# A change to a kernel

A Trainium2 kernel in Tile. Each change is traced through the code before it is run; then its result is given, and at the end why.

## The inputs

From the reference program:

~~~python
D_MODEL = 1024
BATCH = 1
SEQ = 2048
DEPTH = 1
CHUNK = 64
N_MIXERS = 2
N_RWKV = (DEPTH + N_MIXERS - 1) // N_MIXERS
N_GLA = DEPTH // N_MIXERS
D_FF = 4 * D_MODEL
NORM_EPS = 1e-5
RWKV_HEAD = 64
RWKV_HEADS = D_MODEL // RWKV_HEAD
N_SHIFT_MIX = 6
DECAY_LORA = max(32, int(round(1.8 * D_MODEL ** 0.5 / 32)) * 32)
A_LORA = max(32, int(round(1.8 * D_MODEL ** 0.5 / 32)) * 32)
GATE_LORA = max(32, int(round(0.6 * D_MODEL ** 0.8 / 32)) * 32)
GN_EPS = 1e-5 * RWKV_HEAD
GLA_HEADS = 4
GLA_QK = D_MODEL // 2
GLA_V = D_MODEL
GLA_DK = GLA_QK // GLA_HEADS
GLA_DV = GLA_V // GLA_HEADS
GLA_GATE_LORA = 16
GLA_GATE_NORMALIZER = 16.0
GLA_IN = 2 * GLA_QK + 2 * GLA_V + GLA_GATE_LORA
kernel_name = "rwkv7_gla_interleaved_hybrid"
_drawn_inputs = setup_inputs
def setup_inputs(seed: int = 0) -> dict:
    key = jax.random.key(seed)
    ks = jax.random.split(key, 32)
    f32 = jnp.float32
    def nrm(k, shape, scale):
        return jax.random.normal(k, shape, f32) * scale
    D = D_MODEL
    return {
        "x": nrm(ks[0], (BATCH, SEQ, D), 1.0),
        "norm_mix_g": 1.0 + nrm(ks[1], (DEPTH, D), 0.02),
        "norm_ffn_g": 1.0 + nrm(ks[2], (DEPTH, D), 0.02),
        "mlp_up": nrm(ks[3], (DEPTH, D, D_FF), D ** -0.5),
        "mlp_down": nrm(ks[4], (DEPTH, D_FF, D), D_FF ** -0.5),
        "rwkv_mu": jax.random.uniform(ks[5], (N_RWKV, N_SHIFT_MIX, D), f32),
        "rwkv_w_rkv": nrm(ks[6], (N_RWKV, 3, D, D), D ** -0.5),
        "rwkv_w0": nrm(ks[7], (N_RWKV, D), 1.0),
        "rwkv_w1": nrm(ks[8], (N_RWKV, D, DECAY_LORA), D ** -0.5),
        "rwkv_w2": nrm(ks[9], (N_RWKV, DECAY_LORA, D), 0.1 * DECAY_LORA ** -0.5),
        "rwkv_a0": nrm(ks[10], (N_RWKV, D), 0.1),
        "rwkv_a1": nrm(ks[11], (N_RWKV, D, A_LORA), D ** -0.5),
        "rwkv_a2": nrm(ks[12], (N_RWKV, A_LORA, D), 0.1 * A_LORA ** -0.5),
        "rwkv_g1": nrm(ks[13], (N_RWKV, D, GATE_LORA), D ** -0.5),
        "rwkv_g2": nrm(ks[14], (N_RWKV, GATE_LORA, D), GATE_LORA ** -0.5),
        "rwkv_k_k": 0.85 + nrm(ks[15], (N_RWKV, D), 0.02),
        "rwkv_k_a": 1.0 + nrm(ks[16], (N_RWKV, D), 0.02),
        "rwkv_r_k": nrm(ks[17], (N_RWKV, RWKV_HEADS, RWKV_HEAD), 0.1),
        "rwkv_lnx_w": 1.0 + nrm(ks[18], (N_RWKV, D), 0.02),
        "rwkv_lnx_b": nrm(ks[19], (N_RWKV, D), 0.02),
        "rwkv_w_o": nrm(ks[20], (N_RWKV, D, D), D ** -0.5),
        "gla_w_in": nrm(ks[21], (N_GLA, D, GLA_IN), D ** -0.5),
        "gla_w_gk2": nrm(ks[22], (N_GLA, GLA_GATE_LORA, GLA_QK), GLA_GATE_LORA ** -0.5),
        "gla_b_gk2": nrm(ks[23], (N_GLA, GLA_QK), 0.1),
        "gla_gnorm_g": 1.0 + nrm(ks[24], (N_GLA, GLA_DV), 0.02),
        "gla_w_o": nrm(ks[25], (N_GLA, GLA_V, D), GLA_V ** -0.5),
        "final_g": 1.0 + nrm(ks[26], (D,), 0.02),
    }
def setup_inputs(seed=0):
    import zlib
    import numpy as np
    out = dict(_drawn_inputs(seed))
    spreads = {}
    factors = {'norm_ffn_g': 9.527,
     'rwkv_w1': 8.0,
     'rwkv_w2': 8.0,
     'rwkv_k_k': 200.0,
     'rwkv_k_a': 5.045,
     'rwkv_lnx_w': 43.894,
     'rwkv_lnx_b': 40.767,
     'final_g': 22.292}
    for name, (base, spread) in spreads.items():
        noise = np.random.default_rng([zlib.crc32(name.encode()), seed]).standard_normal(out[name].shape)
        drawn = base * np.exp(spread * noise) if base else spread * noise
        out[name] = __import__('jax').numpy.asarray(drawn.astype(out[name].dtype))
    for name, factor in factors.items():
        out[name] = (out[name] * factor).astype(out[name].dtype)
    return out
~~~

## The kernel

This version passes the check below. Parts that the changes do not touch are left out, as marked.

~~~python
import math
from contextlib import ExitStack
import concourse.bass as bass
import concourse.tile as tile
from concourse import mybir
from concourse.masks import make_identity
from concourse._compat import with_exitstack
F32 = mybir.dt.float32
F32R = mybir.dt.float32r
AF = mybir.ActivationFunctionType
ALU = mybir.AluOpType
AX = mybir.AxisListType
PSUM = bass.MemoryType.PSUM
DRAM = bass.MemoryType.DRAM
P = 128
T = 2048
D = 1024
KT = D // P
FT = 4 * D // P
NH = 16
TB = 512
NB = T // TB
WIN = 128
NWB = TB // WIN
CH = 32
NC = WIN // CH
KAPPA = math.exp(-0.5)
SHIFT = KAPPA * WIN / 2
NORM_EPS = 1e-5
GN_EPS = 1e-5 * 64
(V_G, V_MR, V_MK, V_MV, V_MW, V_MA, V_MG, V_W0, V_A0, V_KK, V_KA, V_RK, V_FFN, V_FIN) = range(14)
@with_exitstack
def trunk(ctx: ExitStack, tc, xn, xt, vecs, lnw, lnb, wr, wk, wv, w1a1, w2, a2,
          g1m, g1t, g2m, g2t, wo, up, down, outT):
    nc = tc.nc
    const = ctx.enter_context(tc.tile_pool(name="const", bufs=1))
    dram = ctx.enter_context(tc.tile_pool(name="dram", bufs=1, space=DRAM))
    ident = const.tile([P, P], F32, tag="ident", name="ident")
    make_identity(nc, ident)
    id4 = const.tile([P, 32], F32, tag="id4", name="id4")
    for q in range(4):
        nc.gpsimd.tensor_copy(id4[32 * q:32 * q + 32], ident[32 * q:32 * q + 32, 32 * q:32 * q + 32])
    vec = const.tile([P, 14, KT], F32, tag="vec", name="vec")
    nc.sync.dma_start(vec, vecs)
    d_ar = [dram.tile([NWB, P, KT, NC, 64], F32, tag=f"d_ar{i}", name=f"d_ar{i}") for i in range(NB)]
    d_bk = [dram.tile([NWB, P, KT, NC, 64], F32, tag=f"d_bk{i}", name=f"d_bk{i}") for i in range(NB)]
    d_ec = [dram.tile([P, KT, NWB], F32, tag=f"d_ec{i}", name=f"d_ec{i}") for i in range(NB)]
    d_v = [dram.tile([TB, 2, 512], F32, tag=f"d_v{i}", name=f"d_v{i}") for i in range(NB)]
    d_bon = [dram.tile([P, NWB, 16], F32, tag=f"d_bon{i}", name=f"d_bon{i}") for i in range(NB)]
    d_g = [dram.tile([TB, 2, 512], F32, tag=f"d_g{i}", name=f"d_g{i}") for i in range(NB)]
    d_hn = [dram.tile([P, KT, TB + 1], F32, tag=f"d_hn{i}", name=f"d_hn{i}") for i in range(NB)]
    class Env:
        def __init__(self, sb, ps, **k):
            self.sb, self.ps = sb, ps
            self.__dict__.update(k)
    def wload(e, src, name, rows=P, cols=512, dup=False, tag="w", pool=None):
        bufs = e.wb if tag == "w" else 2
        raw = e.sb.tile([P, 512], F32, tag="wraw", name=f"{name}_w", bufs=e.wr)
        if dup:
            nc.sync.dma_start(raw[0:rows, 0:cols], src)
            nc.sync.dma_start(raw[rows:2 * rows, 0:cols], src)
            rows = 2 * rows
        else:
            nc.sync.dma_start(raw[0:rows, 0:cols], src)
        hi = (pool or e.sb).tile([P, 512], F32R, tag=tag + "h", name=f"{name}_wh", bufs=bufs)
        lo = (pool or e.sb).tile([P, 512], F32R, tag=tag + "l", name=f"{name}_wl", bufs=bufs)
        nc.scalar.copy(hi[0:rows, 0:cols], raw[0:rows, 0:cols])
        nc.vector.tensor_tensor(lo[0:rows, 0:cols], raw[0:rows, 0:cols], hi[0:rows, 0:cols], ALU.subtract)
        return hi, lo
    def mm3(out, lhs, rhs, first, last):
        nc.tensor.matmul(out, lhs[0], rhs[0], start=first, stop=False)
        nc.tensor.matmul(out, lhs[0], rhs[1], start=False, stop=False)
        nc.tensor.matmul(out, lhs[1], rhs[0], start=False, stop=last)
    def split(e, src, name):
        hi = e.sb.tile([P, TB], F32R, tag="sh", name=f"{name}h", bufs=e.xb)
        lo = e.sb.tile([P, TB], F32R, tag="sl", name=f"{name}l", bufs=e.xb)
        nc.scalar.copy(hi, src)
        nc.vector.tensor_tensor(lo, src, hi, ALU.subtract)
        return hi, lo
    ommu = const.tile([P, 6, KT], F32, tag="ommu", name="ommu")
    nc.vector.tensor_scalar(out=ommu, in0=vec[:, V_MR:V_MR + 6, :], scalar1=-1.0, scalar2=1.0, op0=ALU.mult, op1=ALU.add)
    def mixed(e, hk, vmu, name, parts=True):
        res = []
        for k in range(KT):
            h = hk(k)
            if parts:
                x32 = e.sb.tile([P, TB], F32, tag="t0", name=f"{name}_{k}", bufs=e.tb)
            elif e.xw:
                x32 = e.sb.tile([P, TB], F32, tag="x32", name=f"{name}_{k}", bufs=e.xw)
            else:
                if k == 0:
                    xall = e.sb.tile([P, KT, TB + 1], F32, tag="hn", name=f"{name}_all")
# ... lines 93 to 97 left out
    def wraw(e, src, name, cols=512):
        w = e.sb.tile([P, 512], F32, tag="wraw", name=name, bufs=e.wr)
        nc.sync.dma_start(w[:, 0:cols], src)
        return w
    def reload_hn(e, i, name):
        def hk(k):
            h = e.sb.tile([P, TB + 1], F32, tag="xs", name=f"{name}{i}_{k}", bufs=e.xs)
            nc.sync.dma_start(h, d_hn[i][:, k, :])
            return h
        return hk
    def v_proj(e, i, hk, parts=True):
        xs_ = mixed(e, hk, V_MV, f"xv{i}", parts)
        for par in range(2):
            pv = [e.ps.tile([P, 512], F32, tag="mm", name=f"pv{i}_{par}_{tt}", bufs=e.mm) for tt in range(NWB)]
# ... lines 112 to 120 left out
            for tt in range(NWB):
                vs = e.sb.tile([P, 512], F32, tag="vs", name=f"vs{i}_{par}_{tt}", bufs=2)
                nc.scalar.copy(vs, pv[tt])
                nc.gpsimd.dma_start(d_v[i][tt * P:tt * P + P, par, :], vs)
    def g_proj(e, i, hk):
        xs_ = mixed(e, hk, V_MG, f"xg{i}", False)
        pt = e.ps.tile([P, TB], F32, tag="mm", name=f"pt{i}", bufs=e.mm)
# ... lines 128 to 132 left out
        ts = e.sb.tile([P, TB], F32, tag="t0", name=f"ts{i}", bufs=e.tb)
        nc.scalar.copy(ts, pt)
        pg = e.ps.tile([P, TB], F32, tag="mm", name=f"pg{i}", bufs=e.mm)
# ... lines 136 to 140 left out
        pt = e.ps.tile([P, TB], F32, tag="mm", name=f"pu{i}", bufs=e.mm)
        nc.tensor.matmul(pt[0:32], id4, ts, start=True, stop=True)
        yield
        s32 = e.sb.tile([P, TB], F32, tag="t0", name=f"sg{i}", bufs=e.tb)
        nc.scalar.activation(s32, pg, AF.Sigmoid)
        G = split(e, s32, f"sg{i}")
        t32 = e.sb.tile([P, TB], F32, tag="t0", name=f"st{i}", bufs=e.tb)
        nc.scalar.activation(t32[0:32], pt[0:32], AF.Sigmoid)
        G3 = e.sb.tile([P, TB], F32R, tag="G3", name=f"G3{i}")
# ... lines 150 to 152 left out
        for par in range(2):
            w = wload(e, g2m[par], f"g2{i}_{par}")
            raw = e.sb.tile([P, 512], F32, tag="wraw", name=f"g2t{i}_{par}", bufs=e.wr)
            for q in range(3):
                nc.sync.dma_start(raw[32 * q:32 * q + 32], g2t[par])
            w3 = e.sb.tile([P, 512], F32R, tag="wh", name=f"g23{i}_{par}", bufs=e.wb)
            nc.scalar.copy(w3[0:96], raw[0:96])
            nc.vector.tensor_tensor(w3[64:96], raw[64:96], w3[64:96], ALU.subtract)
            for tt in range(NWB):
                c = slice(tt * P, tt * P + P)
                pm = e.ps.tile([P, 512], F32, tag="mm", name=f"pm{i}_{par}_{tt}", bufs=e.mm)
                mm3(pm, (G[0][:, c], G[1][:, c]), w, True, False)
                nc.tensor.matmul(pm, G3[0:96, c], w3[0:96], start=False, stop=True)
                gs = e.sb.tile([P, 512], F32, tag="vs", name=f"gs{i}_{par}_{tt}", bufs=2)
# ... lines 167 to 170 left out
    am = pm_.enter_context(tc.tile_pool(name="am", bufs=1, side="right"))
    psm = pm_.enter_context(tc.tile_pool(name="psm", bufs=1, space=PSUM, side="right"))
    ae = pe_.enter_context(tc.tile_pool(name="ae", bufs=1))
    pse = pe_.enter_context(tc.tile_pool(name="pse", bufs=1, space=PSUM))
    e = Env(am, psm, wb=3, wr=3, xb=10, tb=3, mm=4, xw=0, xs=2)
    hn = am.tile([P, KT, TB + 1], F32, tag="hn", name="hn")
    nc.gpsimd.memset(hn[:, :, 0:1], 0.0)
    kappa_b = ae.tile([P, 2], F32, tag="kappa_b", name="kappa_b")
    nc.gpsimd.memset(kappa_b[:, 0:1], SHIFT)
    nc.gpsimd.memset(kappa_b[:, 1:2], -SHIFT)
    half = ae.tile([P, 4, KT], F32, tag="half", name="half")
    for n, v in enumerate((V_KK, V_W0, V_A0, V_KA)):
        nc.vector.tensor_scalar_mul(half[:, n, :], vec[:, v, :], 0.5)
    omka = ae.tile([P, KT], F32, tag="omka", name="omka")
    nc.vector.tensor_scalar(out=omka, in0=half[:, 3, :], scalar1=-1.0, scalar2=1.0, op0=ALU.mult, op1=ALU.add)
    ones = ae.tile([P, WIN], F32, tag="ones", name="ones")
    nc.gpsimd.memset(ones, 1.0)
    selk = ae.tile([P, 2, 32], F32, tag="selk", name="selk")
    nc.gpsimd.memset(selk, 0.0)
    for h in range(2):
        for par in range(2):
            nc.gpsimd.memset(selk[64 * par:64 * par + 64, h, 2 * h + par:2 * h + par + 1], 1.0)
    selb = ae.tile([P, KT, P], F32R, tag="selb", name="selb")
    sel16 = ae.tile([P, 2, KT], F32, tag="sel16", name="sel16")
    selb32 = ae.tile([P, KT, 2, 64], F32, tag="ag", name="selb32")
    nc.gpsimd.memset(selb32, 0.0)
    for m in range(KT):
        for par in range(2):
# ... lines 199 to 205 left out
    cum = ae.tile([P, 4, NWB, WIN + 1], F32, tag="cum", name="cum")
# ... lines 207 to 209 left out
    def head(i):
        t0 = i * TB
        ss = am.tile([P, 2, NWB], F32, tag="ss", name=f"ss{i}")
        for tt in range(NWB):
            for hf in range(2):
                xs = am.tile([P, 512], F32, tag="xs", name=f"xs{i}_{tt}_{hf}", bufs=2)
                nc.sync.dma_start(xs, xn[t0 + tt * P:t0 + tt * P + P, hf * 512:hf * 512 + 512])
                nc.scalar.activation(xs, xs, AF.Square, accum_out=ss[:, hf, tt:tt + 1])
        rs = am.tile([P, NWB], F32, tag="rs", name=f"rs{i}")
# ... lines 219 to 222 left out
        psB = pse.tile([P, TB], F32, tag="bc", name=f"psB{i}", bufs=1)
# ... lines 224 to 228 left out
        for k in range(KT):
            xk = am.tile([P, TB], F32, tag="xs", name=f"xk{i}_{k}", bufs=2)
# ... lines 231 to 233 left out
    def lora(i):
        psL = psm.tile([P, TB], F32, tag="mm", name=f"psL{i}", bufs=e.mm)
        for hf in range(2):
            wl = am.tile([P, 512], F32, tag="wraw", name=f"wl{i}_{hf}", bufs=e.wr)
            nc.sync.dma_start(wl, w1a1[hf])
            ws = am.tile([P, 4, 2, 64], F32, tag="wsc", name=f"ws{i}_{hf}", bufs=1)
            wm = am.tile([P, 512], F32, tag="wsm", name=f"wm{i}_{hf}", bufs=1)
# ... lines 241 to 249 left out
        tw = am.tile([P, TB], F32, tag="t0", name=f"tw{i}", bufs=e.tb)
        TW = ae.tile([P, TB], F32R, tag="TW", name=f"TW{i}", bufs=2)
        TA = ae.tile([P, TB], F32R, tag="TA", name=f"TA{i}", bufs=2)
# ... lines 253 to 258 left out
    RB = 8
    KB = 10
    def r_proj(i, then):
        rr = rks[i][0]
        xs_ = mixed(e, lambda k: hn[:, k, :], V_MR, f"xr{i}")
        for m in range(KT):
            if m == AHEAD:
                then()
            pm = psm.tile([P, TB], F32, tag="mm", name=f"pr{i}_{m}", bufs=e.mm)
# ... lines 268 to 272 left out
            rr.append(ae.tile([P, TB], F32, tag="rr", name=f"rr{i}_{m}", bufs=RB))
            nc.scalar.copy(rr[m], pm)
            yield
    def k_proj(i):
        kr = []
        psN = pse.tile([P, TB], F32, tag="sumn", name=f"psN{i}", bufs=1)
        rks[i] = [[], kr, psN]
        xs_ = mixed(e, lambda k: hn[:, k, :], V_MK, f"xk{i}")
        for m in range(KT):
            pm = psm.tile([P, TB], F32, tag="mm", name=f"pk{i}_{m}", bufs=e.mm)
# ... lines 283 to 287 left out
            kr.append(ae.tile([P, TB], F32, tag="kr", name=f"kr{i}_{m}", bufs=KB))
            nc.scalar.copy(kr[m], pm)
            sq = ae.tile([P, TB], F32, tag="sq", name=f"sq{i}_{m}", bufs=2)
            nc.scalar.activation(sq, pm, AF.Square, scale=vec[:, V_KK, m:m + 1])
            j = m % 4
            nc.tensor.matmul(psN[32 * j:32 * j + 32], selk[:, m // 4, :], sq, start=(m < 4), stop=(m >= 4),
                             skip_group_check=True, tile_position=(0, 32 * j))
            yield
    def epilogue(i):
        rr, kr, psN = rks[i]
        TW, TA = tws[i]
        nn = ae.tile([P, TB], F32, tag="nn", name=f"nn{i}")
# ... lines 300 to 302 left out
        nh = ae.tile([P, TB], F32R, tag="nh", name=f"nh{i}")
        nl = ae.tile([P, TB], F32R, tag="nl", name=f"nl{i}")
        nc.scalar.copy(nh, nn)
        nc.vector.tensor_tensor(nl, nn, nh, ALU.subtract)
        yield
        ec = ae.tile([P, KT, NWB], F32, tag="ec", name=f"ec{i}")
        psO = pse.tile([P, TB], F32, tag="sumo", name=f"psO{i}", bufs=1)
        for hf in range(2):
            w2p = wload(e, w2[hf], f"w2{i}_{hf}", rows=64, dup=True, tag="w2", pool=ae)
            a2p = wload(e, a2[hf], f"a2{i}_{hf}", rows=64, dup=True, tag="w2", pool=ae)
            ag = ae.tile([P, 4, TB], F32, tag="ag", name=f"ag{i}_{hf}")
            for mm in range(4):
                m = hf * 4 + mm
                c = slice(mm * P, mm * P + P)
                pz = pse.tile([P, TB], F32, tag="ez", name=f"pz{i}_{m}", bufs=1)
                nc.tensor.matmul(pz, w2p[0][:, c], TW, start=True, stop=False)
                nc.tensor.matmul(pz, w2p[1][0:64, c], TW[0:64], start=False, stop=True)
                nc.scalar.activation(cum[:, mm, :, 1:WIN + 1], pz.rearrange("p (w t) -> p w t", w=NWB), AF.Tanh,
                                     scale=0.5, bias=half[:, 1, m:m + 1])
                for wd in range(NWB):
                    cv = cum[:, mm, wd, 1:WIN + 1]
                    nc.vector.tensor_tensor_scan(cv, ones, cv, 0.0, ALU.add, ALU.add)
                pq = pse.tile([P, TB], F32, tag="ez", name=f"pq{i}_{m}", bufs=1)
                nc.tensor.matmul(pq, a2p[0][:, c], TA, start=True, stop=False)
                nc.tensor.matmul(pq, a2p[1][64:128, c], TA[64:128], start=False, stop=True)
                nc.scalar.activation(ag[:, mm, :], pq, AF.Tanh, scale=0.5, bias=half[:, 2, m:m + 1])
            yield
            for mm in range(4):
                m = hf * 4 + mm
                ex = ae.tile([P, NWB, WIN + 1], F32, tag="ex", name=f"ex{i}_{m}")
                ei = ae.tile([P, NWB, WIN], F32, tag="ei", name=f"ei{i}_{m}")
                nc.scalar.activation(ex, cum[:, mm], AF.Exp, scale=-KAPPA / 2, bias=kappa_b[:, 0:1])
                nc.scalar.activation(ei, cum[:, mm, :, 1:WIN + 1], AF.Exp, scale=KAPPA / 2, bias=kappa_b[:, 1:2])
                nc.scalar.activation(ec[:, m, :], cum[:, mm, :, WIN], AF.Exp, scale=-KAPPA / 2)
                pn = pse.tile([P, TB], F32, tag="bc", name=f"pn{i}_{m}", bufs=1)
                nc.tensor.matmul(pn, selb[:, m, :], nh, start=True, stop=False)
                nc.tensor.matmul(pn, selb[:, m, :], nl, start=False, stop=True)
                kkn = ae.tile([P, TB], F32, tag="kkn", name=f"kkn{i}_{m}", bufs=1)
                nc.vector.scalar_tensor_tensor(kkn, kr[m], half[:, 0, m:m + 1], pn, ALU.mult, ALU.mult)
                ar = ae.tile([P, NWB, NC, 64], F32, tag="arbk", name=f"ar{i}_{m}", bufs=3)
                bk = ae.tile([P, NWB, NC, 64], F32, tag="arbk", name=f"bk{i}_{m}", bufs=3)
                def v4(t):
                    return t.rearrange("p (w c t) -> p w c t", w=NWB, c=NC)
# ... lines 346 to 349 left out
                nc.vector.tensor_mul(ar[:, :, :, CH:64], v4(rr[m]), exr)
                nc.vector.scalar_tensor_tensor(kkn, ag[:, mm, :], 1.0, kkn, ALU.add, ALU.mult)
                nc.vector.tensor_mul(bk[:, :, :, 0:CH], v4(kkn), eiv)
                km = ae.tile([P, TB], F32, tag="km", name=f"km{i}_{m}", bufs=2)
                nc.scalar.activation(km, ag[:, mm, :], AF.Identity, scale=half[:, 3, m:m + 1], bias=omka[:, m:m + 1])
                nc.vector.tensor_mul(km, km, kr[m])
                nc.vector.tensor_mul(bk[:, :, :, CH:64], v4(km), eiv)
                rk = ae.tile([P, TB], F32, tag="km", name=f"rk{i}_{m}", bufs=2)
# ... lines 358 to 362 left out
                nc.gpsimd.dma_start(d_bk[i][:, :, m].rearrange("w p c z -> p w (c z)"), bk.rearrange("p w c z -> p w (c z)"))
                yield
        nc.gpsimd.dma_start(d_ec[i], ec)
        so = ae.tile([P, TB], F32, tag="nn", name=f"so{i}")
        nc.scalar.copy(so, psO)
        pb = pse.tile([P, NWB, 16], F32, tag="bc", name=f"pb{i}", bufs=1)
        for tt in range(NWB):
            nc.tensor.matmul(pb[:, tt, :], so[:, tt * P:tt * P + P], sel16.rearrange("p a m -> p (a m)"),
                             start=(tt == 0), stop=True, skip_group_check=True)
        bon = ae.tile([P, NWB, 16], F32, tag="bon", name=f"bon{i}")
        nc.vector.tensor_copy(bon, pb)
        nc.gpsimd.dma_start(d_bon[i], bon)
        yield
    def run(g):
        for _ in g:
            pass
    def interleave(main, side, pattern):
        n = iter(pattern)
        for _ in main:
            for _ in range(next(n, 0)):
                next(side, None)
    def ahead(i):
        if i < NB:
            head(i)
            lora(i)
    AHEAD = 2
    PATR = (1, 1, 1, 1, 1, 1, 0, 0)
    PATK = (0, 1, 1, 1, 1, 1, 1, 0)
    PATV = (1, 1, 1, 1, 1, 1, 1, 1, 1, 1, 1, 1, 0, 0, 0, 0)
    def hn_of(k):
        return hn[:, k, :]
# ... lines 394 to 399 left out
    for i in range(NB - 1):
        side = epilogue(i)
        interleave(r_proj(i, lambda: ahead(i + 1)), side, PATR)
        interleave(k_proj(i + 1), side, PATK)
        run(side)
    side = epilogue(NB - 1)
    interleave(r_proj(NB - 1, lambda: None), side, PATR)
    interleave(v_proj(e, NB - 1, hn_of), side, PATV)
    run(side)
    run(g_proj(e, 0, reload_hn(e, 0, "g")))
    pe_.close()
    bq = ctx.enter_context(tc.tile_pool(name="bq", bufs=1))
    psb = ctx.enter_context(tc.tile_pool(name="psb", bufs=1, space=PSUM))
    lnwb = bq.tile([P, D], F32, tag="lnwb", name="lnwb")
    nc.sync.dma_start(lnwb, lnw.to_broadcast((P, D)))
    lnbb = bq.tile([P, D], F32, tag="lnbb", name="lnbb")
    nc.sync.dma_start(lnbb, lnb.to_broadcast((P, D)))
    mask = bq.tile([P, 64], F32, tag="mask", name="mask")
# ... lines 418 to 426 left out
    M = bq.tile([P, 32, 32], F32, tag="M", name="M")
    nc.gpsimd.memset(M, 0.0)
    NS = NC + 1
    suv = [[bq.tile([P, 8, 64], F32, tag=f"suv{a}{b}", name=f"suv{a}{b}") for b in range(2)] for a in range(NS)]
# ... lines 431 to 433 left out
    NLS = 2
    ls = [[bq.tile([P, 8, 64], F32, tag=f"ls{a}{b}", name=f"ls{a}{b}") for b in range(2)] for a in range(NLS)]
# ... lines 436 to 439 left out
    xbd = bq.tile([P, 4, NC, P], F32, tag="xbd", name="xbd")
    nc.gpsimd.memset(xbd, 0.0)
    zts = {}
    EARLY = 10
    class Win:
        pass
    def b_pre(w, r, bp, ps, cfg):
        i, wd = divmod(w, NWB)
        Le = bp.tile([P, 8, NC, 64], F32, tag="Le", name=f"Le{w}", bufs=cfg["l"])
        Lo = bp.tile([P, 8, NC, 64], F32, tag="Lo", name=f"Lo{w}", bufs=cfg["l"])
        bk = bp.tile([P, 8, NC, 64], F32, tag="Bk", name=f"Bk{w}", bufs=cfg["l"])
        ec = bp.tile([P, KT], F32, tag="ecw", name=f"ecw{w}", bufs=cfg["l"])
        bon = bp.tile([P, 16], F32, tag="bonw", name=f"bonw{w}", bufs=cfg["l"])
        nc.gpsimd.memset(Le[64:128], 0.0)
        nc.gpsimd.memset(Lo[0:64], 0.0)
        nc.sync.dma_start(Le[0:64], d_ar[i][wd, 0:64])
        nc.sync.dma_start(Lo[64:128], d_ar[i][wd, 64:128])
        nc.sync.dma_start(bk, d_bk[i][wd])
        nc.sync.dma_start(ec, d_ec[i][:, :, wd])
        nc.sync.dma_start(bon, d_bon[i][:, wd, :])
        sy = bp.tile([P, 8, NC, 32], F32, tag="sys", name=f"sy{w}")
        for c in range(NC):
            sc = ps.tile([P, 8, 64], F32, tag="pre", name=f"sc{w}_{c}", bufs=cfg["pre"])
            for p in range(8):
                nc.tensor.matmul(sc[64:128, p, :], bk[:, p, c, :], Le[:, p, c, :], start=(p == 0), stop=True, skip_group_check=True)
                nc.tensor.matmul(sc[0:64, p, :], bk[:, p, c, :], Lo[:, p, c, :], start=(p == 0), stop=True, skip_group_check=True)
            nc.scalar.copy(sy[0:96, :, c, :], sc[0:96, :, 0:32])
            nc.vector.tensor_tensor(Le[64:128, :, c, :], sc[64:128], mask[64:128].unsqueeze(1).to_broadcast((64, 8, 64)), ALU.mult)
            nc.vector.tensor_tensor(Lo[0:64, :, c, :], sc[0:64], mask[0:64].unsqueeze(1).to_broadcast((64, 8, 64)), ALU.mult)
            yield
        nc.vector.transpose(M[0:96], sy[0:96].rearrange("s p c t -> s t (p c)"))
        nc.gpsimd.affine_select(out=M[0:96], in_=M[0:96], compare_op=ALU.is_gt, fill=0.0, base=0,
                                pattern=[[1, 32], [-1, 32]], channel_multiplier=0)
        tmp = bp.tile([P, 256], F32, tag="tmp", name=f"tmp{w}")
        for s in range(1, 31):
            n = 31 - s
            tv = tmp[0:96, 0:n * s].rearrange("p (t c) -> p t c", c=s)
            nc.vector.tensor_tensor(tv, M[0:96, s + 1:32, s:s + 1].to_broadcast((96, n, s)), M[0:96, s:s + 1, 0:s].to_broadcast((96, n, s)), ALU.mult)
            nc.vector.tensor_tensor(M[0:96, s + 1:32, 0:s], M[0:96, s + 1:32, 0:s], tv, ALU.add)
            if s % 5 == 0:
                yield
        nc.gpsimd.memset(M[0:96].rearrange("p a b -> p (a b)")[:, 0:1024:33], 1.0)
        r.Le, r.Lo, r.bk, r.ec, r.bon = Le, Lo, bk, ec, bon
    def b_inv(w, bp):
        iv = bp.tile([P, 8, NC, 32], F32, tag="sys", name=f"iv{w}")
        nc.vector.transpose(iv[0:96].rearrange("s p c t -> s t (p c)"), M[0:96])
        for q in range(4):
            r = slice(32 * q, 32 * q + 32)
            src = slice(64 * (q // 2), 64 * (q // 2) + 32)
            hq = slice(4 * (q % 2), 4 * (q % 2) + 4)
            (nc.vector.tensor_copy if q % 2 else nc.scalar.copy)(xbd[r, :, :, r], iv[src, hq])
    def b_chain(w, r, bp, ps, cfg):
        i, wd = divmod(w, NWB)
        Le, Lo, bk, ec = r.Le, r.Lo, r.bk, r.ec
        for c in range(NC):
            n = w * NC + c
            S = suv[n % NS]
            Sn = suv[(n + 1) % NS]
            lsc = ls[n % NLS]
            r0 = wd * WIN + c * CH
            nc.sync.dma_start(S[0][96:128], d_v[i][r0:r0 + CH, 0, :].rearrange("t (p v) -> t p v", v=64))
            nc.sync.dma_start(S[1][32:64], d_v[i][r0:r0 + CH, 1, :].rearrange("t (p v) -> t p v", v=64))
            if c % 2 == 0:
                for hf in range(2):
                    pb = ps.tile([P, 4, P], F32, tag="pre", name=f"pb{w}_{c}_{hf}", bufs=cfg["pre"])
                    for k in range(4):
                        nc.tensor.transpose(pb[:, k, :], bk[:, hf * 4 + k, c:c + 2, :].rearrange("d c t -> d (c t)"), ident)
                    for e2 in range(2):
                        src = slice(64 * e2, 64 * e2 + 64)
                        dst = ls[(n + e2) % NLS]
                        nc.scalar.copy(dst[0][64:128, hf * 4:hf * 4 + 4], pb[src, :, 0:64])
                        nc.scalar.copy(dst[1][0:64, hf * 4:hf * 4 + 4], pb[src, :, 64:128])
            pw = ps.tile([P, 4, 64], F32, tag="chain", name=f"pw{w}_{c}", bufs=2)
            for k in range(4):
                for (L, Sx, q, p) in ((Lo, S[1], 0, k), (Lo, S[1], 1, 4 + k), (Le, S[0], 2, k), (Le, S[0], 3, 4 + k)):
                    nc.tensor.matmul(pw[32 * q:32 * q + 32, k, :], L[:, p, c, 0:32], Sx[:, p, :], start=(k == 0), stop=True,
                                     skip_group_check=True, tile_position=(0, 32 * q))
            ws = bp.tile([P, 4, 64], F32, tag="ws", name=f"ws{w}_{c}", bufs=2)
            nc.vector.tensor_copy(ws, pw)
            pu = ps.tile([P, 4, 64], F32, tag="chain", name=f"pu{w}_{c}", bufs=2)
            for k in range(4):
                nc.tensor.matmul(pu[:, k, :], xbd[:, k, c, :], ws[:, k, :], start=(k == 0), stop=True, skip_group_check=True)
            nc.vector.tensor_copy(S[0][64:96, 0:4], pu[64:96])
            nc.vector.tensor_copy(S[0][64:96, 4:8], pu[96:128])
            nc.scalar.copy(S[1][0:32, 0:4], pu[0:32])
            nc.scalar.copy(S[1][0:32, 4:8], pu[32:64])
            pS = ps.tile([P, 8, 64], F32, tag="chain", name=f"pS{w}_{c}", bufs=2)
            for p in range(8):
                nc.tensor.matmul(pS[0:64, p, :], lsc[0][:, p, :], S[0][:, p, :], start=(p == 0), stop=True, skip_group_check=True)
                nc.tensor.matmul(pS[64:128, p, :], lsc[1][:, p, :], S[1][:, p, :], start=(p == 0), stop=True, skip_group_check=True)
            for par in range(2):
                r = slice(64 * par, 64 * par + 64)
                if c == NC - 1:
                    nc.vector.tensor_tensor(Sn[par][r], pS[r], ec[r].unsqueeze(2).to_broadcast((64, 8, 64)), ALU.mult)
                else:
                    nc.scalar.copy(Sn[par][r], pS[r])
            yield
    def b_fin(w, r, bp, ps, cfg):
        i, wd = divmod(w, NWB)
        Le, Lo, bon = r.Le, r.Lo, r.bon
        if wd == 0:
            zts[i] = [(bp if i % 2 else zq).tile([P, 4, TB], F32, tag=f"zh{i % 2}{q}", name=f"zt{i}_{q}") for q in range(2)]
        zt = zts[i]
        for par, L in ((0, Le), (1, Lo)):
            y = ps.tile([P, 8, 64], F32, tag="y", name=f"y{w}_{par}", bufs=cfg["y"])
            for p in range(8):
                for c in range(NC):
                    nc.tensor.matmul(y[32 * c:32 * c + 32, p, :], L[:, p, c, 32:64], suv[(w * NC + c) % NS][par][:, p, :],
                                     start=(p == 0), stop=True, skip_group_check=True, tile_position=(0, 32 * c))
            vb = bp.tile([P, 8, 64], F32, tag="vb", name=f"vb{w}_{par}")
            gb = bp.tile([P, 8, 64], F32, tag="gb", name=f"gb{w}_{par}")
            nc.sync.dma_start(vb, d_v[i][wd * WIN:wd * WIN + WIN, par, :].rearrange("t (h v) -> t h v", v=64))
            nc.sync.dma_start(gb, d_g[i][wd * WIN:wd * WIN + WIN, par, :].rearrange("t (h v) -> t h v", v=64))
            cols = slice(par * 512, par * 512 + 512)
            nc.vector.tensor_tensor(vb, vb, bon[:, par * 8:par * 8 + 8].unsqueeze(2).to_broadcast((P, 8, 64)), ALU.mult)
            nc.vector.tensor_add(vb, vb, lnbb[:, cols].rearrange("p (h v) -> p h v", v=64))
            st = bp.tile([P, 2, 8], F32, tag="st", name=f"st{w}_{par}", bufs=2)
            nc.vector.tensor_reduce(st[:, 0, :], y, AX.X, ALU.add)
            nc.vector.tensor_scalar_mul(st[:, 0, :], st[:, 0, :], 1.0 / 64)
            yc = bp.tile([P, 8, 64], F32, tag="yc", name=f"yc{w}_{par}")
            nc.vector.tensor_tensor(yc, y, st[:, 0, :].unsqueeze(2).to_broadcast((P, 8, 64)), ALU.subtract)
            nc.scalar.activation(y, yc, AF.Square)
            nc.vector.tensor_reduce(st[:, 1, :], y, AX.X, ALU.add)
            nc.vector.tensor_scalar(out=st[:, 1, :], in0=st[:, 1, :], scalar1=1.0 / 64, scalar2=GN_EPS, op0=ALU.mult, op1=ALU.add)
            nc.vector.reciprocal(st[:, 1, :], st[:, 1, :])
            nc.scalar.sqrt(st[:, 1, :], st[:, 1, :])
            nc.vector.tensor_tensor(yc, yc, st[:, 1, :].unsqueeze(2).to_broadcast((P, 8, 64)), ALU.mult)
            nc.vector.tensor_mul(yc, yc, lnwb[:, cols].rearrange("p (h v) -> p h v", v=64))
            nc.vector.tensor_add(yc, yc, vb)
            nc.vector.tensor_mul(yc, yc, gb)
            pz = ps.tile([P, 4, P], F32, tag=cfg["ptag"], name=f"pz{w}_{par}", bufs=cfg["y"])
            ycf = yc.rearrange("p h v -> p (h v)")
            for k in range(4):
                nc.tensor.transpose(pz[:, k, :], ycf[:, k * P:k * P + P], ident)
            nc.scalar.copy(zt[par][:, :, wd * WIN:wd * WIN + WIN], pz)
            yield
    def stage_b(i, bp, ps, cfg):
        w0, w1 = i * NWB, (i + 1) * NWB
        r = Win()
        yield from b_pre(w0, r, bp, ps, cfg)
        b_inv(w0, bp)
        for w in range(w0, w1):
            nxt = Win()
            if w + 1 < w1 and cfg["l"] > 1:
                yield from b_pre(w + 1, nxt, bp, ps, cfg)
            yield from b_chain(w, r, bp, ps, cfg)
            if w + 1 < w1 and cfg["l"] > 1:
                b_inv(w + 1, bp)
            yield from b_fin(w, r, bp, ps, cfg)
            if w + 1 < w1 and cfg["l"] == 1:
                yield from b_pre(w + 1, nxt, bp, ps, cfg)
                b_inv(w + 1, bp)
            r = nxt
    p0 = ExitStack()
    b0 = p0.enter_context(tc.tile_pool(name="b0", bufs=1))
    side = stage_b(0, b0, psb, dict(l=2, pre=1, y=1, ptag="y"))
    for _ in range(EARLY):
        next(side)
    pm_.close()
    zq = ctx.enter_context(tc.tile_pool(name="zq", bufs=1, side="right"))
    with ExitStack() as pf:
        fp = pf.enter_context(tc.tile_pool(name="fp", bufs=1, side="right"))
        psf = pf.enter_context(tc.tile_pool(name="psf", bufs=1, space=PSUM, side="right"))
        FILL = (("v", 1), ("g", 1), ("v", 2), ("g", 2), ("g", 3))
        e = Env(fp, psf, wb=2, wr=6, xb=1, tb=2, mm=4, xw=16, xs=3)
        for f, i in FILL:
            for _ in (v_proj if f == "v" else g_proj)(e, i, reload_hn(e, i, f), *((False,) if f == "v" else ())):
                pass
        with tc.high_priority(100000):
            for _ in side:
                pass
    p0.close()
    bp = ctx.enter_context(tc.tile_pool(name="bp", bufs=1))
    cp = ctx.enter_context(tc.tile_pool(name="cp", bufs=1, side="right"))
    ps = ctx.enter_context(tc.tile_pool(name="cps", bufs=1, space=PSUM, side="right"))
    e = Env(cp, ps, wb=5, wr=3, xb=8)
    ones32 = cp.tile([P, 33], F32, tag="ones32", name="ones32")
    nc.vector.memset(ones32[:, 0:32], 1.0)
    nc.vector.memset(ones32[:, 32:33], 1.0 / 32.0)
    def norm(h, name):
        pss = ps.tile([P, TB], F32, tag="nrm", name=f"{name}s", bufs=1)
        for k in range(KT):
            sq = cp.tile([P, TB], F32, tag="t0", name=f"{name}q{k}", bufs=2)
            nc.scalar.activation(sq, h[k], AF.Square)
            j = k % 4
            nc.tensor.matmul(pss[32 * j:32 * j + 32], ones32[:, 0:32], sq, start=(k < 4), stop=(k >= 4),
                             skip_group_check=True, tile_position=(0, 32 * j))
        s = cp.tile([P, TB], F32, tag="t0", name=f"{name}c", bufs=2)
        nc.scalar.copy(s, pss)
        pt = ps.tile([P, NWB], F32, tag="nrm", name=f"{name}t", bufs=1)
        for tt in range(NWB):
            nc.tensor.matmul(pt[:, tt:tt + 1], s[:, tt * P:tt * P + P], ones32[:, 32:33], start=(tt == 0), stop=True, skip_group_check=True)
        rs = cp.tile([P, NWB], F32, tag="rs", name=f"{name}r", bufs=2)
        nc.vector.tensor_scalar(out=rs, in0=pt, scalar1=1.0 / D, scalar2=NORM_EPS, op0=ALU.mult, op1=ALU.add)
        nc.vector.reciprocal(rs, rs)
        nc.scalar.sqrt(rs, rs)
        pb = ps.tile([P, TB], F32, tag="nrm", name=f"{name}b", bufs=1)
        for tt in range(NWB):
            nc.tensor.matmul(pb[:, tt * P:tt * P + P], rs[:, tt:tt + 1].to_broadcast((P, P)), ident,
                             start=(tt == 0), stop=True, skip_group_check=True)
        rb = cp.tile([P, TB], F32, tag="rb", name=f"{name}B")
        nc.scalar.copy(rb, pb)
        return rb
    FG = 4
    UB = 5
    def c_out(i):
        t0 = i * TB
        zt = zts[i]
        zs = [split(e, zt[k // 4][:, k % 4, :], f"z{i}_{k}") for k in range(KT)]
        hh = [(bp if i % 2 else zq).tile([P, 4, TB], F32, tag=f"zh{i % 2}{q}", name=f"h{i}_{q}") for q in range(2)]
        h = hs[i] = [hh[m // 4][:, m % 4, :] for m in range(KT)]
        for m in range(KT):
            po = ps.tile([P, TB], F32, tag="mm", name=f"po{i}_{m}", bufs=3)
            for hf in range(2):
                w = wload(e, wo[m, hf], f"o{i}_{m}_{hf}")
                for kk in range(4):
                    k = hf * 4 + kk
                    mm3(po, (w[0][:, kk * P:kk * P + P], w[1][:, kk * P:kk * P + P]), zs[k], k == 0, k == KT - 1)
            nc.sync.dma_start(h[m], xt[m, :, t0:t0 + TB])
            nc.vector.tensor_add(h[m], po, h[m])
            yield
    def c_norm(i):
        h = hs[i]
        rb = norm(h, f"n{i}")
        ns = nss[i] = []
        for k in range(KT):
            n32 = cp.tile([P, TB], F32, tag="t0", name=f"hn{i}_{k}", bufs=2)
            nc.vector.scalar_tensor_tensor(n32, h[k], vec[:, V_FFN, k:k + 1], rb, ALU.mult, ALU.mult)
            ns.append(split(e, n32, f"hn{i}_{k}"))
    def c_up(i, f):
        ns = nss[i]
        pu = ps.tile([P, TB], F32, tag="mm", name=f"pu{i}_{f}", bufs=3)
        for hf in range(2):
            w = wload(e, up[f, hf], f"u{i}_{f}_{hf}")
            for kk in range(4):
                k = hf * 4 + kk
                mm3(pu, (w[0][:, kk * P:kk * P + P], w[1][:, kk * P:kk * P + P]), ns[k], k == 0, k == KT - 1)
        rl = cp.tile([P, TB], F32, tag="rl", name=f"rl{i}_{f}", bufs=2)
        nc.scalar.activation(rl, pu, AF.Relu)
        nc.scalar.activation(rl, rl, AF.Square)
        uh = cp.tile([P, TB], F32R, tag="uh", name=f"uh{i}_{f}", bufs=UB)
        ul = cp.tile([P, TB], F32R, tag="ul", name=f"ul{i}_{f}", bufs=UB)
        nc.scalar.copy(uh, rl)
        nc.vector.tensor_tensor(ul, rl, uh, ALU.subtract)
        return uh, ul
    def c_down(i, g, mh, us):
        h = hs[i]
        ws_ = [wload(e, down[g * FG + f, mh], f"d{i}_{g}_{f}_{mh}") for f in range(FG)]
        for mm in range(4):
            m = mh * 4 + mm
            pd = ps.tile([P, TB], F32, tag="mm", name=f"pd{i}_{g}_{m}", bufs=3)
            for f in range(FG):
                mm3(pd, (ws_[f][0][:, mm * P:mm * P + P], ws_[f][1][:, mm * P:mm * P + P]), us[f], f == 0, f == FG - 1)
            nc.vector.tensor_add(h[m], h[m], pd)
    def c_final(i):
        h = hs[i]
        rb = norm(h, f"f{i}")
        for k in range(KT):
            o = cp.tile([P, TB], F32, tag="t0", name=f"o{i}_{k}", bufs=2)
            nc.vector.scalar_tensor_tensor(o, h[k], vec[:, V_FIN, k:k + 1], rb, ALU.mult, ALU.mult)
            nc.gpsimd.dma_start(outT[k, :, i * TB:i * TB + TB], o)
    hs, nss = {}, {}
    def phase_c():
        yield from c_out(0)
        c_norm(0)
        for i in range(NB):
            us = []
            for f in range(FG):
                us.append(c_up(i, f))
                yield
            for g in range(FT // FG):
                last = g + 1 == FT // FG
                nxt = [] if last else [c_up(i, g * FG + FG)]
                c_down(i, g, 0, us)
                yield
                if last and i + 1 < NB:
                    yield "complete"
                    yield from c_out(i + 1)
                    c_norm(i + 1)
                    yield i + 2
                c_down(i, g, 1, us)
                yield
                us = nxt
                if not last:
                    for f in range(1, FG):
                        us.append(c_up(i, g * FG + FG + f))
                        yield
            c_final(i)
    cfg = dict(l=1, pre=1, y=1, ptag="y")
    SPREAD = 1.6
    side = stage_b(1, bp, psb, cfg)
    acc = 0.0
    for step in phase_c():
        if step == "complete":
            for _ in side:
                pass
        elif step and step < NB:
            side = stage_b(step, bp, psb, cfg)
        acc += SPREAD
        while acc >= 1.0:
            acc -= 1.0
            next(side, None)
def _layout(inp):
    import numpy as np
    def c(a):
        return np.ascontiguousarray(a)
# ... lines 746 to 752 left out
    def lhs(w):
        w = np.asarray(w)
        k, m = w.shape
        return c(w.reshape(2, k // 256, P, m // P, P).transpose(3, 0, 2, 1, 4).reshape(m // P, 2, P, k // 2))
# ... lines 757 to 760 left out
    return {
# ... lines 762 to 765 left out
        "lnb": c(np.asarray(inp["rwkv_lnx_b"])[0][eo].reshape(1, D)),
        "wr": lhs(wrkv[0]),
        "wk": lhs(wrkv[1]),
        "wv": c(wrkv[2][:, eo].reshape(KT, P, 2, 512).transpose(2, 0, 1, 3)),
# ... lines 770 to 780 left out
def kernel(**inputs):
    import numpy as np
    import concourse.bacc as bacc
    from concourse.bass_utils import run_bass_kernel_spmd
    nc = bacc.Bacc("TRN2", target_bir_lowering=False, num_devices=1)
    arrays, args = {}, []
    for name, a in _layout(inputs).items():
        arrays[f"in_{name}"] = a
        args.append(nc.dram_tensor(f"in_{name}", a.shape, mybir.dt.from_np(a.dtype), kind="ExternalInput").ap())
    args.append(nc.dram_tensor("out_0", (KT, P, T), F32, kind="ExternalOutput").ap())
# ... lines 791 to 796 left out
~~~

## The check

Each version is built for the chip and then run in the instruction-level simulator with its race detector on. The run must end, and the outputs must be finite and agree with the reference within bounds. A version can fail by a data race, a semaphore race, a deadlock, NaN or inf, wrong values, a read of memory that it has not written, or a refusal by the build. The simulator fills memory that was never written with NaN and refuses most reads of bytes that still belong to an earlier tile. Tile gives a tile its slot at its first write; tiles of one tag take their slots in the order in which the code first writes them, while other ready work may be reordered; a deadlock over slots is found when the kernel is built.

## Change 1, to the kernel above

~~~diff
--- before.py
+++ after.py
@@ -440,7 +440,8 @@
     xbd = bq.tile([P, 4, NC, P], F32, tag="xbd", name="xbd")
     nc.gpsimd.memset(xbd, 0.0)
     zts = {}
-    EARLY = 10
+    EARLY = 1
+    CB = 1
     class Win:
         pass
     def b_pre(w, r, bp, ps, cfg):
@@ -449,7 +450,7 @@
         Lo = bp.tile([P, 8, NC, 64], F32, tag="Lo", name=f"Lo{w}", bufs=cfg["l"])
         bk = bp.tile([P, 8, NC, 64], F32, tag="Bk", name=f"Bk{w}", bufs=cfg["l"])
         ec = bp.tile([P, KT], F32, tag="ecw", name=f"ecw{w}", bufs=cfg["l"])
-        bon = bp.tile([P, 16], F32, tag="bonw", name=f"bonw{w}", bufs=cfg["l"])
+        bon = bp.tile([P, 16], F32, tag="bonw", name=f"bonw{w}", bufs=2)
         nc.gpsimd.memset(Le[64:128], 0.0)
         nc.gpsimd.memset(Lo[0:64], 0.0)
         nc.sync.dma_start(Le[0:64], d_ar[i][wd, 0:64])
@@ -509,21 +510,21 @@
                         dst = ls[(n + e2) % NLS]
                         nc.scalar.copy(dst[0][64:128, hf * 4:hf * 4 + 4], pb[src, :, 0:64])
                         nc.scalar.copy(dst[1][0:64, hf * 4:hf * 4 + 4], pb[src, :, 64:128])
-            pw = ps.tile([P, 4, 64], F32, tag="chain", name=f"pw{w}_{c}", bufs=2)
+            pw = ps.tile([P, 4, 64], F32, tag="chain", name=f"pw{w}_{c}", bufs=CB)
             for k in range(4):
                 for (L, Sx, q, p) in ((Lo, S[1], 0, k), (Lo, S[1], 1, 4 + k), (Le, S[0], 2, k), (Le, S[0], 3, 4 + k)):
                     nc.tensor.matmul(pw[32 * q:32 * q + 32, k, :], L[:, p, c, 0:32], Sx[:, p, :], start=(k == 0), stop=True,
                                      skip_group_check=True, tile_position=(0, 32 * q))
             ws = bp.tile([P, 4, 64], F32, tag="ws", name=f"ws{w}_{c}", bufs=2)
             nc.vector.tensor_copy(ws, pw)
-            pu = ps.tile([P, 4, 64], F32, tag="chain", name=f"pu{w}_{c}", bufs=2)
+            pu = ps.tile([P, 4, 64], F32, tag="chain", name=f"pu{w}_{c}", bufs=CB)
             for k in range(4):
                 nc.tensor.matmul(pu[:, k, :], xbd[:, k, c, :], ws[:, k, :], start=(k == 0), stop=True, skip_group_check=True)
             nc.vector.tensor_copy(S[0][64:96, 0:4], pu[64:96])
             nc.vector.tensor_copy(S[0][64:96, 4:8], pu[96:128])
             nc.scalar.copy(S[1][0:32, 0:4], pu[0:32])
             nc.scalar.copy(S[1][0:32, 4:8], pu[32:64])
-            pS = ps.tile([P, 8, 64], F32, tag="chain", name=f"pS{w}_{c}", bufs=2)
+            pS = ps.tile([P, 8, 64], F32, tag="chain", name=f"pS{w}_{c}", bufs=CB)
             for p in range(8):
                 nc.tensor.matmul(pS[0:64, p, :], lsc[0][:, p, :], S[0][:, p, :], start=(p == 0), stop=True, skip_group_check=True)
                 nc.tensor.matmul(pS[64:128, p, :], lsc[1][:, p, :], S[1][:, p, :], start=(p == 0), stop=True, skip_group_check=True)
@@ -534,18 +535,22 @@
                 else:
                     nc.scalar.copy(Sn[par][r], pS[r])
             yield
-    def b_fin(w, r, bp, ps, cfg):
-        i, wd = divmod(w, NWB)
-        Le, Lo, bon = r.Le, r.Lo, r.bon
-        if wd == 0:
-            zts[i] = [(bp if i % 2 else zq).tile([P, 4, TB], F32, tag=f"zh{i % 2}{q}", name=f"zt{i}_{q}") for q in range(2)]
-        zt = zts[i]
-        for par, L in ((0, Le), (1, Lo)):
-            y = ps.tile([P, 8, 64], F32, tag="y", name=f"y{w}_{par}", bufs=cfg["y"])
+    def b_y(w, r, ps):
+        r.y = []
+        for par, L in ((0, r.Le), (1, r.Lo)):
+            y = ps.tile([P, 8, 64], F32, tag=f"y{par}", name=f"y{w}_{par}")
             for p in range(8):
                 for c in range(NC):
                     nc.tensor.matmul(y[32 * c:32 * c + 32, p, :], L[:, p, c, 32:64], suv[(w * NC + c) % NS][par][:, p, :],
                                      start=(p == 0), stop=True, skip_group_check=True, tile_position=(0, 32 * c))
+            r.y.append(y)
+    def b_fin(w, r, bp, ps, cfg):
+        i, wd = divmod(w, NWB)
+        bon = r.bon
+        if wd == 0:
+            zts[i] = [(bp if i % 2 else zq).tile([P, 4, TB], F32, tag=f"zh{i % 2}{q}", name=f"zt{i}_{q}") for q in range(2)]
+        zt = zts[i]
+        for par, y in enumerate(r.y):
             vb = bp.tile([P, 8, 64], F32, tag="vb", name=f"vb{w}_{par}")
             gb = bp.tile([P, 8, 64], F32, tag="gb", name=f"gb{w}_{par}")
             nc.sync.dma_start(vb, d_v[i][wd * WIN:wd * WIN + WIN, par, :].rearrange("t (h v) -> t h v", v=64))
@@ -567,7 +572,7 @@
             nc.vector.tensor_mul(yc, yc, lnwb[:, cols].rearrange("p (h v) -> p h v", v=64))
             nc.vector.tensor_add(yc, yc, vb)
             nc.vector.tensor_mul(yc, yc, gb)
-            pz = ps.tile([P, 4, P], F32, tag=cfg["ptag"], name=f"pz{w}_{par}", bufs=cfg["y"])
+            pz = ps.tile([P, 4, P], F32, tag=f"y{par}", name=f"pz{w}_{par}")
             ycf = yc.rearrange("p h v -> p (h v)")
             for k in range(4):
                 nc.tensor.transpose(pz[:, k, :], ycf[:, k * P:k * P + P], ident)
@@ -575,24 +580,22 @@
             yield
     def stage_b(i, bp, ps, cfg):
         w0, w1 = i * NWB, (i + 1) * NWB
-        r = Win()
+        r, last = Win(), None
         yield from b_pre(w0, r, bp, ps, cfg)
         b_inv(w0, bp)
         for w in range(w0, w1):
-            nxt = Win()
-            if w + 1 < w1 and cfg["l"] > 1:
-                yield from b_pre(w + 1, nxt, bp, ps, cfg)
             yield from b_chain(w, r, bp, ps, cfg)
-            if w + 1 < w1 and cfg["l"] > 1:
+            if last:
+                yield from b_fin(w - 1, last, bp, ps, cfg)
+            b_y(w, r, ps)
+            last, r = r, Win()
+            if w + 1 < w1:
+                yield from b_pre(w + 1, r, bp, ps, cfg)
                 b_inv(w + 1, bp)
-            yield from b_fin(w, r, bp, ps, cfg)
-            if w + 1 < w1 and cfg["l"] == 1:
-                yield from b_pre(w + 1, nxt, bp, ps, cfg)
-                b_inv(w + 1, bp)
-            r = nxt
+        yield from b_fin(w1 - 1, last, bp, ps, cfg)
     p0 = ExitStack()
     b0 = p0.enter_context(tc.tile_pool(name="b0", bufs=1))
-    side = stage_b(0, b0, psb, dict(l=2, pre=1, y=1, ptag="y"))
+    side = stage_b(0, b0, psb, dict(l=2, pre=1))
     for _ in range(EARLY):
         next(side)
     pm_.close()
@@ -617,7 +620,7 @@
     nc.vector.memset(ones32[:, 0:32], 1.0)
     nc.vector.memset(ones32[:, 32:33], 1.0 / 32.0)
     def norm(h, name):
-        pss = ps.tile([P, TB], F32, tag="nrm", name=f"{name}s", bufs=1)
+        pss = psb.tile([P, TB], F32, tag="y0", name=f"{name}s")
         for k in range(KT):
             sq = cp.tile([P, TB], F32, tag="t0", name=f"{name}q{k}", bufs=2)
             nc.scalar.activation(sq, h[k], AF.Square)
@@ -626,14 +629,14 @@
                              skip_group_check=True, tile_position=(0, 32 * j))
         s = cp.tile([P, TB], F32, tag="t0", name=f"{name}c", bufs=2)
         nc.scalar.copy(s, pss)
-        pt = ps.tile([P, NWB], F32, tag="nrm", name=f"{name}t", bufs=1)
+        pt = psb.tile([P, NWB], F32, tag="y0", name=f"{name}t")
         for tt in range(NWB):
             nc.tensor.matmul(pt[:, tt:tt + 1], s[:, tt * P:tt * P + P], ones32[:, 32:33], start=(tt == 0), stop=True, skip_group_check=True)
         rs = cp.tile([P, NWB], F32, tag="rs", name=f"{name}r", bufs=2)
         nc.vector.tensor_scalar(out=rs, in0=pt, scalar1=1.0 / D, scalar2=NORM_EPS, op0=ALU.mult, op1=ALU.add)
         nc.vector.reciprocal(rs, rs)
         nc.scalar.sqrt(rs, rs)
-        pb = ps.tile([P, TB], F32, tag="nrm", name=f"{name}b", bufs=1)
+        pb = psb.tile([P, TB], F32, tag="y0", name=f"{name}b")
         for tt in range(NWB):
             nc.tensor.matmul(pb[:, tt * P:tt * P + P], rs[:, tt:tt + 1].to_broadcast((P, P)), ident,
                              start=(tt == 0), stop=True, skip_group_check=True)
@@ -642,6 +645,7 @@
         return rb
     FG = 4
     UB = 5
+    MM = 4
     def c_out(i):
         t0 = i * TB
         zt = zts[i]
@@ -649,7 +653,7 @@
         hh = [(bp if i % 2 else zq).tile([P, 4, TB], F32, tag=f"zh{i % 2}{q}", name=f"h{i}_{q}") for q in range(2)]
         h = hs[i] = [hh[m // 4][:, m % 4, :] for m in range(KT)]
         for m in range(KT):
-            po = ps.tile([P, TB], F32, tag="mm", name=f"po{i}_{m}", bufs=3)
+            po = ps.tile([P, TB], F32, tag="mm", name=f"po{i}_{m}", bufs=MM)
             for hf in range(2):
                 w = wload(e, wo[m, hf], f"o{i}_{m}_{hf}")
                 for kk in range(4):
@@ -668,7 +672,7 @@
             ns.append(split(e, n32, f"hn{i}_{k}"))
     def c_up(i, f):
         ns = nss[i]
-        pu = ps.tile([P, TB], F32, tag="mm", name=f"pu{i}_{f}", bufs=3)
+        pu = ps.tile([P, TB], F32, tag="mm", name=f"pu{i}_{f}", bufs=MM)
         for hf in range(2):
             w = wload(e, up[f, hf], f"u{i}_{f}_{hf}")
             for kk in range(4):
@@ -687,7 +691,7 @@
         ws_ = [wload(e, down[g * FG + f, mh], f"d{i}_{g}_{f}_{mh}") for f in range(FG)]
         for mm in range(4):
             m = mh * 4 + mm
-            pd = ps.tile([P, TB], F32, tag="mm", name=f"pd{i}_{g}_{m}", bufs=3)
+            pd = ps.tile([P, TB], F32, tag="mm", name=f"pd{i}_{g}_{m}", bufs=MM)
             for f in range(FG):
                 mm3(pd, (ws_[f][0][:, mm * P:mm * P + P], ws_[f][1][:, mm * P:mm * P + P]), us[f], f == 0, f == FG - 1)
             nc.vector.tensor_add(h[m], h[m], pd)
@@ -725,7 +729,7 @@
                         us.append(c_up(i, g * FG + FG + f))
                         yield
             c_final(i)
-    cfg = dict(l=1, pre=1, y=1, ptag="y")
+    cfg = dict(l=1, pre=1)
     SPREAD = 1.6
     side = stage_b(1, bp, psb, cfg)
     acc = 0.0
~~~

### Trace

**Step 1, the hunks.**
- `EARLY` goes from 10 to 1, and the new name `CB = 1` is added.
- `bon` is fixed at `bufs=2`.
- `pw`, `pu` and `pS` (psb tag "chain") go from two banks to `CB`.
- `b_fin` is split. `b_y` does the y matmuls into psb tags y0 and y1, and `b_fin` reads `r.y`.
- `pz` uses tag y0 or y1.
- `stage_b` is reordered to chain(w), fin(w-1), y(w), pre(w+1), inv(w+1), with a trailing fin. Its cfg loses `y` and `ptag`.
- `norm` moves `pss`, `pt` and `pb` from cps "nrm" to psb "y0".
- `po`, `pu` and `pd` (cps "mm") go from 3 to `MM = 4`.

**Step 2, PSUM banks.** psb held pre 1 + chain 2 + y 1 = 4. Now it holds pre 1 + chain 1 + y0 1 + y1 1 = 4. Beside it, psm and then psf hold mm 4. Later cps held mm 3 + nrm 1 = 4, and now holds mm 4. The total is 8 of 8 in each phase. `y` is 8·64·4 = 2048 B, one bank; `pz`, `pss` and `pb` are 2048 B; `pt` is smaller. The tiles without `bufs` take the pool's `bufs=1`.

**Step 3, names.** After the edit cfg is read only for "l" and "pre", and both dicts give these. `CB` and `MM` are assigned before any generator that uses them runs. `r.Le, r.Lo, r.bk, r.ec, r.bon` come from `b_pre`, and `r.y` from `b_y`. `if last:` sees None on the first trip and a `Win` object, which is true, afterwards.

**Step 4, EARLY = 1.** The first `next` ends at c = 0 of `b_pre(0)`. Could `zq` be used before it exists? In the side stage it is used only in `b_fin`, more than 14 steps in, and `zq` is opened right after `pm_.close()`. The loop under `high_priority` drains the rest before `p0.close()`. Tags first written after `fp` opens are nothing new: ten steps formerly ended inside `b_pre`, before any "ws", "vb" or "yc". Stage 0 reads `d_v[0]` and `d_g[0]`; `g_proj(e, 0, ...)` runs before. Part of the bodies writing these is left out, but the order of the calls is unchanged.

**Step 5, chain with one bank.** `pw` is read by `tensor_copy(ws, pw)`. `pu` is first written by matmuls that need `ws`, so `pw` can be released by then. `pu` is read by four copies into S. `pS` needs those rows of S, so it naturally follows. `pS` is read by the writes to Sn, and the next `pw` needs Sn. Each tile's last reader never needs the next tile of the tag, so no cycle forms. The transposes go through tag "pre", whose `pb` is read by copies to `ls` before the next `pb`.

**Step 6, the suv ring.** NS = 5. For w = 0, `b_y` reads slots 0, 1, 2, 3; chain(0) has written the state for n = 4 into slot 4. Chain(1) at c = 0 has n = 4 and writes Sn slot 0, which `b_y(0)` reads. `b_y(0)` is coded before chain(1), so it reads the old state and Tile adds the write-after-read wait. Middle, w = 5: reads n = 20..23, slots 0..3; chain(6) starts at n = 24 and writes slot 0 next, again after `b_y(5)`. Last, w = 15: nothing follows. Delaying fin does not lengthen any suv read, since the matmuls stayed in `b_y`.

**Step 7, L tiles and bon.** In phase C l = 1. `Le{w+1}` needs the slot of `Le{w}`, whose last reader is `b_y(w)`, coded just before `b_pre(w+1)`. `b_fin(w)` no longer touches Le or Lo. Is bon live too long? bon0 is read by fin(0), coded after chain(1), while bon1 is already loaded: two live, `bufs=2`. bon2 comes in `b_pre(2)`, after fin(0), and takes bon0's slot. That closes with no third live copy. `ec{w}` is last read in chain(w). The cost in bp is 64 B of data, small.

**Step 8, M and xbd.** `b_pre(w+1)` rewrites M after `b_inv(w)` has read it. `b_inv(w+1)` writes xbd after chain(w)'s matmuls. Both are in code order, with dependencies through the tiles.

**Step 9, order inside y0 and y1.** The sequence on y0 is y{w-1}_0, pz{w-1}_0, y{w}_0. `pz` needs `yc`, made after the last read of y{w-1}_0. `b_y(w)` comes after both parities of fin(w-1), and pz{w-1}_0 is released by the copy to zt. On y1 the same holds, independently. The start flags stay one per 32-partition quadrant at p = 0; the Trainium skill's PSUM page states that has_written is cleared per bank and quadrant, so the four column groups do not clear each other.

**Step 10, norm sharing y0.** Now y{w}_0 stays live over a whole `b_pre` and `b_chain`. Could `norm` be coded inside that span? Steps of a stage: pre has 4 + 6 = 10 yields, chain has 4, and `b_y` comes only on the 15th `next`.
- `c_norm(0)`: `c_out(0)` yields 8 times, so side has floor(12.8) = 12 steps. It stands in chain(4) at c = 1, and no y0 tile has been written by stage 1.
- `c_norm(i+1)` for i = 0, 1, 2: "complete" has drained side, and the last pz on y0 has its copy.
- `c_final(0)` and `c_final(1)`: the new stage gets the steps of `yield i + 2` and of one more yield, at most 4, which is inside `b_pre`.
- `c_final(2)` and `c_final(3)`: side is exhausted, as stage 4 is never made.

So no y tile is outstanding in any call. The later y waits for `pb`, whose reader `nc.scalar.copy(rb, pb)` needs nothing from the side stage. Inside norm, `s` frees `pss` before `pt`, and `rs` frees `pt` before `pb`.

**Step 11, zh tags.** zt2 takes h0's slots in zq. fin(8) is coded beyond step 14 of stage 2, now even later, hence after `c_final(0)`. `c_out(i+1)` reads `zts[i+1]` after the drain, which includes the trailing `b_fin(w1 - 1, ...)`. Stage 0's trailing fin ends before `p0.close()`, and its zt lies in zq.

**Step 12, weighing.** mm with four slots only adds room. The riskiest access is `pss` in "y0" beside a long-lived `y{w}_0`. It is closed by `yield "complete"` with its drain, and by the counts of 12 and at most 4 against 15. The next riskiest is the delayed read of `bon`, closed by `bufs=2`. No fault was found, so the forecast is a pass. What doubt remains lies in the scheduler under the larger high-priority block.

Verdict before the run: it passes the check (chance of passing: 90 in 100).

### Result

The version passed the check.

## Why change 1 passed

A near version deadlocked:

~~~text
DeadlockException: Deadlock detected!
Tile pv1_0_3_6263 (needed by I-6269, InstMatmult from kernel.py::119) is waiting for a slot of tag 'mm' of pool 'psf' (bufs=3); all of that tag's slots are held by pv1_0_0_6260, pv1_0_1_6261, pv1_0_2_6262.
Tile v1_0_6_6300 (needed by I-6301, InstDMACopy from kernel.py::100) is waiting for a slot of tag 'wraw' of pool 'fp' (bufs=6); all of that tag's slots are held by v1_0_0_6264, v1_0_1_6270, v1_0_2_6276, v1_0_3_6282, v1_0_4_6288, v1_0_5_6294.
[cut]
~~~

From that version to this one (the hunks that bear on the fault; 8 others are left out):

~~~diff
--- before.py
+++ after.py
@@ -441,5 +441,6 @@
     nc.gpsimd.memset(xbd, 0.0)
     zts = {}
-    EARLY = 10
+    EARLY = 1
+    CB = 1
     class Win:
         pass
@@ -510,5 +511,5 @@
                         nc.scalar.copy(dst[0][64:128, hf * 4:hf * 4 + 4], pb[src, :, 0:64])
                         nc.scalar.copy(dst[1][0:64, hf * 4:hf * 4 + 4], pb[src, :, 64:128])
-            pw = ps.tile([P, 4, 64], F32, tag="chain", name=f"pw{w}_{c}", bufs=2)
+            pw = ps.tile([P, 4, 64], F32, tag="chain", name=f"pw{w}_{c}", bufs=CB)
             for k in range(4):
                 for (L, Sx, q, p) in ((Lo, S[1], 0, k), (Lo, S[1], 1, 4 + k), (Le, S[0], 2, k), (Le, S[0], 3, 4 + k)):
@@ -517,5 +518,5 @@
             ws = bp.tile([P, 4, 64], F32, tag="ws", name=f"ws{w}_{c}", bufs=2)
             nc.vector.tensor_copy(ws, pw)
-            pu = ps.tile([P, 4, 64], F32, tag="chain", name=f"pu{w}_{c}", bufs=2)
+            pu = ps.tile([P, 4, 64], F32, tag="chain", name=f"pu{w}_{c}", bufs=CB)
             for k in range(4):
                 nc.tensor.matmul(pu[:, k, :], xbd[:, k, c, :], ws[:, k, :], start=(k == 0), stop=True, skip_group_check=True)
@@ -524,5 +525,5 @@
             nc.scalar.copy(S[1][0:32, 0:4], pu[0:32])
             nc.scalar.copy(S[1][0:32, 4:8], pu[32:64])
-            pS = ps.tile([P, 8, 64], F32, tag="chain", name=f"pS{w}_{c}", bufs=2)
+            pS = ps.tile([P, 8, 64], F32, tag="chain", name=f"pS{w}_{c}", bufs=CB)
             for p in range(8):
                 nc.tensor.matmul(pS[0:64, p, :], lsc[0][:, p, :], S[0][:, p, :], start=(p == 0), stop=True, skip_group_check=True)
@@ -535,8 +536,8 @@
                     nc.scalar.copy(Sn[par][r], pS[r])
             yield
-    def b_y(w, r):
+    def b_y(w, r, ps):
         r.y = []
         for par, L in ((0, r.Le), (1, r.Lo)):
-            y = (psy if par else psb).tile([P, 8, 64], F32, tag="y", name=f"y{w}_{par}")
+            y = ps.tile([P, 8, 64], F32, tag=f"y{par}", name=f"y{w}_{par}")
             for p in range(8):
                 for c in range(NC):
@@ -572,5 +573,5 @@
             nc.vector.tensor_add(yc, yc, vb)
             nc.vector.tensor_mul(yc, yc, gb)
-            pz = (psy if par else psb).tile([P, 4, P], F32, tag="y", name=f"pz{w}_{par}")
+            pz = ps.tile([P, 4, P], F32, tag=f"y{par}", name=f"pz{w}_{par}")
             ycf = yc.rearrange("p h v -> p (h v)")
             for k in range(4):
@@ -600,10 +601,9 @@
     pm_.close()
     zq = ctx.enter_context(tc.tile_pool(name="zq", bufs=1, side="right"))
-    psy = ctx.enter_context(tc.tile_pool(name="psy", bufs=1, space=PSUM, side="right"))
     with ExitStack() as pf:
         fp = pf.enter_context(tc.tile_pool(name="fp", bufs=1, side="right"))
         psf = pf.enter_context(tc.tile_pool(name="psf", bufs=1, space=PSUM, side="right"))
         FILL = (("v", 1), ("g", 1), ("v", 2), ("g", 2), ("g", 3))
-        e = Env(fp, psf, wb=2, wr=6, xb=1, tb=2, mm=3, xw=16, xs=3)
+        e = Env(fp, psf, wb=2, wr=6, xb=1, tb=2, mm=4, xw=16, xs=3)
         for f, i in FILL:
             for _ in (v_proj if f == "v" else g_proj)(e, i, reload_hn(e, i, f), *((False,) if f == "v" else ())):
~~~

The tightest place is the PSUM budget. `v_proj` allocates four accumulators per parity, `pv = [... for tt in range(NWB)]` with `bufs=e.mm`, and copies them out only in the later `tt` loop. The rule, from the code and the message, is that tag "mm" needs at least NWB = 4 slots where, as here, "wraw" has fewer slots (six) than the KT = 8 weight tiles of a parity.

The near version opened `psy` for one bank and cut psf to `mm=3`: psb 1 + 2 + 1, psy 1, psf 3, eight banks in all. Its message matches: `pv1_0_3` waits for "mm" while `pv1_0_0`, `pv1_0_1` and `pv1_0_2` hold all three slots. The weight loads then pile up, `v1_0_6` behind six held wraw slots, likely because the stalled matmuls never release them.

This version keeps `mm=4` and pays for the second y bank with `CB = 1`: psb is pre 1 + chain 1 + y0 1 + y1 1, psf 4, again eight. One chain bank suffices, since `pw` is last read by `nc.vector.tensor_copy(ws, pw)` before `pu` is written, `pu` by the copies into S before `pS`, and `pS` by the copies to Sn, which the next `pw` reads.

Sharing y0 with `norm` holds because `yield "complete"` drains the side stage and no y tile is outstanding at any norm call.

The trace in hindsight. The forecast was right. Step 2 decided it with the eight-bank sum and mm kept at 4, and step 5 showed that one chain bank forms no cycle. Step 2 did not say why mm must be 4: the four live `pv` tiles were not named. Recounted: 10 yields in `b_pre`, 4 in `b_chain`, 12 side steps before `c_norm(0)`, at most 4 before `c_final(0)` and `c_final(1)`, and slots 0 to 3 for w = 5. Step 4 leaned on partly left-out bodies of `v_proj` and `g_proj` for the writes of `d_v` and `d_g`. The result settles, for the build and simulator, the doubt about the larger high-priority block; nothing about a chip is settled.

To carry over. When a change moves PSUM banks between pools, check each tag's slots against the tiles its loop holds open before the first is released, as with the NWB accumulators of `v_proj`, besides adding the banks to eight.
